# A change to a kernel

A Trainium2 kernel in raw Bass. Each change is traced through the code before it is run; then its result is given, and at the end why.

## The inputs

From the reference program:

~~~python
D_MODEL = 1024
BATCH = 1
SEQ = 512
DEPTH = 1
CTX_LEN = 256
GRID_W = 64
D_MIX = D_MODEL
D_CONV = D_MIX // 2
D_RWKV = D_MIX - D_CONV
RWKV_HEAD = 64
RWKV_HEADS = D_RWKV // RWKV_HEAD
W_LORA = 64
A_LORA = 64
G_LORA = 128
N_DIR = 2
D_FF = ((8 * D_MODEL // 3 + 127) // 128) * 128
PROJ = 3 * D_CONV + 3 * D_RWKV + W_LORA + A_LORA + G_LORA
RMS_EPS = 1e-6
GN_EPS = 64e-5
DECAY_SCALE = math.exp(-0.5)
MIX_WIDTH = D_MODEL
HG_HEADS = 4
HG_DK = 128
HG_DV = 128
HG_KEY_WIDTH = HG_HEADS * HG_DK
HG_VAL_WIDTH = HG_HEADS * HG_DV
HG_CHUNK = 64
ATT_HEADS = 8
ATT_KV_HEADS = 2
ATT_GROUP = ATT_HEADS // ATT_KV_HEADS
ATT_HD = 64
ATT_Q_WIDTH = ATT_HEADS * ATT_HD
ATT_KV_WIDTH = ATT_KV_HEADS * ATT_HD
WINDOW = 128
ATT_BLOCK = 128
HG_COLS = 2 * HG_KEY_WIDTH + 2 * HG_VAL_WIDTH
ATT_COLS = ATT_Q_WIDTH + 2 * ATT_KV_WIDTH
IN_COLS = HG_COLS + ATT_COLS
D_FF_2 = 2816
CONV_W = 3
EPS = 1e-6
_drawn_inputs = setup_inputs
def setup_inputs(seed=0):
    out = dict(first_inputs(seed))
    for name, value in second_inputs(seed + 1).items():
        if name != "x":
            out[name + "_2"] = value
    return out
def setup_inputs(seed=0):
    import zlib
    import numpy as np
    out = dict(_drawn_inputs(seed))
    spreads = {}
    factors = {'ctx': 3.706,
     'c_ctx': 8.0,
     'rw_w_up': 3.573,
     'rw_k_k': 8.0,
     'rw_k_a': 5.677,
     'rw_ln_g': 3.886,
     'rw_ln_b': 8.0,
     'ffn_conv_b': 8.0,
     'b_attn_2': 3.978,
     'hg_norm_w_2': 5.973,
     'sinks_2': 8.0,
     'norm_ffn_w_2': 3.902,
     'conv_b_2': 5.795,
     'final_norm_w_2': 2.865}
    for name, (base, spread) in spreads.items():
        noise = np.random.default_rng([zlib.crc32(name.encode()), seed]).standard_normal(out[name].shape)
        drawn = base * np.exp(spread * noise) if base else spread * noise
        out[name] = __import__('jax').numpy.asarray(drawn.astype(out[name].dtype))
    for name, factor in factors.items():
        out[name] = (out[name] * factor).astype(out[name].dtype)
    return out
~~~

## The kernel

This version passes the check below. Parts that the changes do not touch are left out, as marked.

~~~python
from contextlib import ExitStack
import numpy as np
import concourse.bass as bass
from concourse import mybir
F32 = mybir.dt.float32
F32R = mybir.dt.float32r
U32 = mybir.dt.uint32
ALU = mybir.AluOpType
ACT = mybir.ActivationFunctionType
AX = mybir.AxisListType
P = 128
D = 1024
KB = D // P
TX = 512
TC = 256
# ... lines 16 to 19 left out
GRID_W = 64
GRID_H = TX // GRID_W
# ... lines 22 to 24 left out
HD = 64
L = 64
NJ = 4
NCC, NCX = TC // L, TX // L
NC = NCC + NCX
LEVELS = 6
HC = 128
NH = 4
NB = TX // HC
# ... lines 34 to 56 left out
def constants():
# ... lines 58 to 61 left out
    def both(a):
# ... lines 63 to 79 left out
        before, upto = (t < s, t <= s) if d == 0 else (t > s, t >= s)
# ... lines 81 to 100 left out
STAGES = (("ADA1", 8, 1), ("W_IN", 8, 2), ("W_INB", 1, 3), ("W_INC", 4, 4), ("ADA2", 16, 1), ("W_OUT", 4, 2),
# ... lines 102 to 106 left out
    for _ in range(_slots):
# ... lines 108 to 118 left out
PIECE, FREED = {}, []
_n = 0
for _name, _slots, _per in STAGES:
    PIECE[_name] = _n
    for _ in range(_slots):
# ... lines 124 to 128 left out
def in_pairs(eng, n, body, peel=False):
    first = 0
    if peel:
        body(0, 0)
        body(0, 1)
        first = 1
# ... lines 135 to 139 left out
def two_blocks(nc, xT, ctxT, vec, con, band, w8, w11, lora, gup, outT):
    with ExitStack() as ctx:
# ... lines 142 to 144 left out
        def sem(*names):
            for name in names:
                s[name] = ctx.enter_context(nc.semaphore(name))
        banks = [ctx.enter_context(nc.psum_tensor(f"bank{b}", [P, 512], F32)) for b in range(8)]
# ... lines 149 to 157 left out
        rstd_c = sb("rstd_c", [P, TC])
        NARENA = 41792
# ... lines 160 to 176 left out
        def low_high(name, at, at_high, n, t):
            lo = overlay(f"{name}_lo", at, F32R, n, t)
# ... lines 179 to 187 left out
        ycv = low_high("ycv", at_px, at_n, 4, TX)
        yrw = low_high("yrw", at_s + 6 * 4 * TX, at_px + 4 * TX, 4, TX)
        w_out = pieces("w_out", 0, at_kk)
# ... lines 191 to 203 left out
            def take(self, *shape):
                n = int(np.prod(shape))
                a = self.of[:, self.at:self.at + n]
                self.at += n
                assert self.at <= NARENA, self.at
                names = " ".join(f"d{i}" for i in range(len(shape)))
                return a.rearrange(f"p ({names}) -> p {names}",
                                   **{f"d{i}": n for i, n in enumerate(shape)}) if len(shape) > 1 else a
        def vcol(name, *shape):
            o, w = VEC[name]
            a = v[:, o:o + w]
            if not shape:
                return a
            names = " ".join(f"d{i}" for i in range(len(shape)))
            return a.rearrange(f"p ({names}) -> p {names}", **{f"d{i}": n for i, n in enumerate(shape)})
# ... lines 219 to 225 left out
        def spread(a, *shape):
            return a.unsqueeze(len(a.shape)).broadcast_to([P, *shape])
        ident, ones, headones = kcol("ident"), kcol("ones"), kcol("headones")
# ... lines 229 to 242 left out
        y_conv, rT, g_lo = px[:, 0:4], px[:, 12:16], px[:, 16]
        y_sum, bonus = px[:, 4:8], px[:, 8:12]
# ... lines 245 to 259 left out
        gup_sb = Area(NARENA - 4 * P).take(4 * P)
# ... lines 261 to 266 left out
        class Scan:
# ... lines 268 to 272 left out
            def rest(self, d):
# ... lines 274 to 278 left out
                self.X, self.Y = (AS.take(NJ, L) for _ in range(2))
# ... lines 280 to 285 left out
        for d, sc in enumerate(scans):
            sc.rest(d)
        state_pad = [gates[:, d, 1, 0:2] for d in range(2)]
        unka = AS.take(NJ)
# ... lines 290 to 297 stand in the diff
        pad1 = [a.rearrange("p y x -> p (y x)")[:, 0:TX + 2] for a in pad]
        conv = [A4.take(TX) for _ in range(2)]
        silu = [A4.take(TX) for _ in range(2)]
        tap_w = [A4.take(10) for _ in range(2)]
        h_2 = Area(at_h).take(KB, TX)
        A5 = Area(0)
        qh, kh, vv, g2, aq = (A5.take(4, TX) for _ in range(5))
# ... lines 305 to 307 left out
        Z = [A5.take(NHB * HC) for _ in range(2)]
# ... lines 309 to 319 left out
        small = [[A6.take(4) for _ in range(5)] for _ in range(4)]
# ... lines 321 to 330 left out
            return slice(0 if i else HC, 2 * HC)
        sem("x_in", "ctx_in", "vec_in", "con_in", "con_in2", "lora_in", "ada_in0", "ada_in1", "ada_in2", "slot_in0", "slot_in1")
        sem("product", "taken")
        sem("silu_c", "ada_row", "ada_turned", "mod", "squares", "square_sum", "mean_sq", "root", "root_mm", "sq_acc", "normed")
# ... lines 335 to 341 stand in the diff
            sem(*(f"{n}{d}" for n in per_scan))
        sem("unka", "pad_S")
        sem("pads_clean", "gate_in", "first_tap", "conv", "silu", "val_free")
        sem("masks_in", "lb", "forget", "cum_f", "cum_scan", "keys_hg", "g_silu", "pads2")
        sem("h_d", "h_e", "h_z", "h_mm", "h_s", "h_t", "h_ec", "h_qe", "h_v_mm", "h_v", "h_k_mm", "h_k", "h_ds", "h_S",
            "h_o_mm", "h_o", "h_r_mm", "h_n")
        sem("a_s_mm", "a_ds", "a_p", "a_es", "a_pn", "a_v_mm", "a_v", "a_t_mm", "a_t", "a_o_mm", "a_o")
        sem("mix2", "out")
        sem("dve_step", "act_step", "pool_step")
        class Steps:
            def __init__(self, eng, name):
                self.eng, self.sem, self.n, self.per, self.i = eng, s[name], 0, 0, 0
            def do(self, ins):
                ins.then_inc(self.sem, 1)
                self.n += 1
            def last(self, but=0):
                self.eng.wait_ge(self.sem, self.n - but + self.per * self.i)
# ... lines 359 to 376 left out
        HALVES = (slice(0, HD), slice(HD, P))
# ... lines 378 to 388 left out
        bank = [banks[0:4], banks[4:8]]
# ... lines 390 to 399 left out
        def _(sp):
# ... lines 401 to 410 left out
            def load_stage(name, src, at, begun=0):
                g = SLOT[name]
                _, n, per = next(st for st in STAGES if st[0] == name)
# ... lines 414 to 470 left out
            for k in range(0, KB, 2):
                sp.wait_ge(s["normed"], 8 * KB + k + 2)
# ... lines 473 to 475 left out
        def _(pe):
            mm = nc.tensor.matmul
# ... lines 478 to 481 left out
            def ada_rows(w, out):
# ... lines 483 to 486 left out
                last.then_inc(s["product"], 1)
# ... lines 488 to 500 left out
            def blocks_summed(sums, src, first, last):
                for b, to in enumerate(sums):
                    ins = narrow(to, src[:, P * b:P * b + P], ones[:, 0:1], start=first, stop=last)
# ... lines 504 to 510 left out
            def root_spread(bank, at):
                for b in range(4):
                    last = nc.tensor.transpose(bank[:, P * b:P * b + P], st[:, at + b:at + b + 1].broadcast_to([P, P]), ident)
                last.then_inc(s["root_mm"], 1)
            def of_block(a, k):
                return a[k // 4][:, k % 4, :] if isinstance(a, list) else a[:, k, :]
            def split_product(out, w, n, hi, lo, k0, first, last, when=None):
                for k in range(n):
                    if when is not None:
                        pe.wait_ge(s[when[0]], when[1] + k + 1)
                    for m, (a, b) in enumerate(((0, lo), (1, hi), (0, hi))):
# ... lines 522 to 536 stand in the diff
                q = len(prods)
                def body(i, u):
                    start = isinstance(i, int) and i == 0
                    if start and u == 0 and begun:
                        return
                    if start and u == 0 and normed is not None:
                        pe.wait_ge(s["w_lo"], n0 + 2)
                        if taken > 1:
                            pe.wait_ge(s["taken"], taken)
                        paired_product([banks[c][:, 0:t] for c, (_, _, t) in enumerate(prods)], w_of[name],
                                       *prods[0][1], normed)
                        return
                    for c, (blk, (hi, lo), t) in enumerate(prods):
                        pe.wait_ge(s["w_lo"], 4 * i + n0 + 2 * u + blk + 1)
                        if not start:
                            pe.wait_ge(s["taken"], 2 * q * i + taken + q * u + c + 1 - 2 * q)
                        if before_last and (i, u, c) == (1, 1, 3):
                            pe.wait_ge(s["head_rec"], 1)
                        split_product(banks[(base + q * u + c) % (2 * q)][:, 0:t], w_of[name][blk], KB, hi, lo, 0, True, True)
                if n == 1:
                    body(0, 0)
                elif before_last:
                    body(0, 0)
                    body(0, 1)
                    body(1, 0)
                    before_last()
                    body(1, 1)
                else:
                    in_pairs(pe, n, body, peel=True)
# ... lines 566 to 573 left out
            def ffn_up(name, used, normed, beside=()):
                n0 = PIECE[name]
                def body(i, u):
                    if isinstance(i, int) and i == 0 and u == 0 and not beside:
                        pe.wait_ge(s["w_lo"], n0 + 2)
                        paired_product([banks[c][:, :] for c in range(2)], w_up, hf_hi, hf_lo, normed)
                        return
                    for c in range(2):
                        pe.wait_ge(s["w_lo"], 4 * i + n0 + 2 * u + c + 1)
                        if not (isinstance(i, int) and i == 0):
                            pe.wait_ge(s[("gate_in", "val_free")[c]], 2 * i + used + u - 1)
                        first = isinstance(i, int) and i == 0 and u == 0 and c == 0
# ... lines 586 to 590 left out
            def ffn_down(name, taken, used):
                n0 = PIECE[name]
                def tile(i, m):
# ... lines 594 to 598 left out
                    for half in range(2):
                        pe.wait_ge(s["w_lo"], 4 * i + n0 + 2 * m + half + 1)
# ... lines 601 to 624 left out
            def done(name, d, count):
                if count > 0:
                    pe.wait_ge(s[f"{name}{d}"], count)
# ... lines 628 to 757 left out
            def dx(m, d, l):
# ... lines 759 to 762 left out
                else:
                    done("Y", d, 5 * m + l - 2)
                turn = sc.Y1 if l == 2 else sc.Y
                if l < LEVELS:
                    last = tiles(lambda j, r: bank[d][2][r, 128 + 32 * j:160 + 32 * j], lambda j, r: turn[r, j, :],
                                 lambda j, r: sc.w[r, j, :])
                else:
# ... lines 770 to 775 stand in the diff
                    g = SLOT["ADA2"] + 2 * (n + 1) + u
                    slot_ready(pe, g, 0)
                    ada_rows(slot_view(g).rearrange("p (c k) m -> p c k m", c=2), banks[0][:, 2 * P * u:2 * P * u + 2 * P])
            def ada_select(n):
# ... lines 780 to 784 left out
            both = (0, 1)
            for n in range(-2, NC):
                m, q = n + 1, n + 2
                inv, prep, ada = 0 <= m < NC, q < NC, -1 <= n < 7
                if n >= 0:
                    for d in both:
                        state_in(n, d)
                if inv:
                    for d in both:
                        nx(m, d, 2)
# ... lines 795 to 800 stand in the diff
                if ada:
                    ada_parts(n)
                if 0 <= n < NC - 1:
                    for d in both:
                        state_terms(n, d)
# ... lines 806 to 811 stand in the diff
                if inv:
                    for d in both:
                        dx(m, d, 3)
                if ada:
                    ada_select(n)
# ... lines 817 to 822 stand in the diff
                    for d in both:
                        dx(m, d, 4)
                    for d in both:
                        nx(m, d, 5)
                if prep:
                    scores(q, 0)
                if inv:
                    for d in both:
# ... lines 831 to 833 left out
                if inv:
                    for d in both:
                        nx(m, d, 6)
                    for d in both:
# ... lines 838 to 864 stand in the diff
            root_spread(banks[4], 0)
            ffn_up("UP1", 0, 3 * KB)
            ffn_down("DOWN1", 43, 0)
# ... lines 868 to 883 left out
            pe.wait_ge(s["w_lo"], n_in2 + 2)
            pe.wait_ge(s["taken"], 51)
            paired_product(paired, w_in2, *h2, 4 * KB)
            def in2(t):
                pe.wait_ge(s["w_lo"], n_in2 + t + 1)
# ... lines 889 to 965 left out
            def outputs(hd):
# ... lines 967 to 971 left out
                for n in range(NB):
                    at = slice(HC * n, HC * n + HC)
                    last = mm(banks[2 + hd % 2][:, at], v_tok2[:, hd, at], sT[:, hd, at], start=True, stop=n == 0)
                    if n > 0:
                        last = mm(banks[2 + hd % 2][:, at], S_in[n][:, hd, :], qe[:, hd, at], start=False, stop=True)
                last.then_inc(s["h_o_mm"], 1)
            def output_sums():
# ... lines 979 to 981 left out
                    for n in range(NB):
                        last = narrow(banks[2][:, NB * hd + n:NB * hd + n + 1], sqg[:, hd, HC * n:HC * n + HC], ones[:, 0:1],
                                      start=True, stop=True)
# ... lines 985 to 991 stand in the diff
                    q = NB * hd + n
                    last = nc.tensor.transpose(banks[3 - hd % 2][:, HC * n:HC * n + HC], st2[:, q:q + 1].broadcast_to([P, P]),
                                               ident)
# ... lines 995 to 1020 left out
            def attended(u):
# ... lines 1022 to 1027 left out
                first = 0 if i else 1
# ... lines 1029 to 1034 left out
            def out2_begun(first, last):
                for n in range(first, last):
                    k = MIXED[n]
                    pe.wait_ge(s["normed"], 6 * KB + n + 1)
                    if n == 0:
                        pe.wait_ge(s["h_n"], NH)
                    for c in range(2):
                        for m, (a, b) in enumerate(((0, mx_lo), (1, mx_hi), (0, mx_hi))):
                            ins = mm(banks[2 + c][:, :], w_out2[c][:, a, k, :], of_block(b, k),
                                     start=n == 0 and m == 0, stop=n == KB - 1 and m == 2)
                        if n == KB - 1:
                            ins.then_inc(s["product"], 1)
# ... lines 1047 to 1051 left out
            pe.wait_ge(s["normed"], 6 * KB)
# ... lines 1053 to 1129 left out
        def _(se):
# ... lines 1131 to 1161 left out
            def split_first(name):
                for c in range(2):
                    split_up(name, 0, 0, c)
# ... lines 1165 to 1204 left out
            def take(to, bank, product, **kw):
                se.wait_ge(s["product"], product)
                act_f(to, bank, ACT.Copy, **kw).then_inc(s["taken"], 1)
# ... lines 1208 to 1263 left out
            def done(name, d, count):
                if count > 0:
                    se.wait_ge(s[f"{name}{d}"], count)
# ... lines 1267 to 1269 left out
            def update_out(n, d):
# ... lines 1271 to 1274 left out
                for e, r in enumerate(HALVES):
                    act_f(values(d, n)[r, 1 - e], four(bank[d][3], NJ * L, L)[r], ACT.Copy).then_inc(s[f"gu{d}"], 1)
            def state_padded(n, d):
# ... lines 1278 to 1280 left out
                for e, r in enumerate(HALVES):
                    act_f(state_pad[d][r, e], scans[d].S[r, n % 2], ACT.Copy).then_inc(s[f"Sp{d}"], 1)
            def decay_exps(q):
                for d, sc in enumerate(scans):
# ... lines 1285 to 1289 left out
                    act_f(sc.pe[:, :, at:at + L], sc.cum, ACT.Exp, scale=-DECAY).then_inc(s[f"pe{d}"], 1)
                    act_f(sc.plast[:, q % 3, :], sc.cum[:, :, end], ACT.Exp, scale=-DECAY).then_inc(s[f"pe{d}"], 1)
                for d, sc in enumerate(scans):
                    done("pe", d, 2 * q + 2)
                    act_f(sc.cum, sc.cum, ACT.Exp, scale=DECAY).then_inc(s[f"einv{d}"], 1)
            def tok_out(m, d):
                done("tok_mm", d, m + 1)
                done("ds_mm", d, m)
                act_f(scans[d].tok.rearrange("p j e t -> p (j e t)"), bank[d][1][:, :], ACT.Copy).then_inc(s[f"tok{d}"], 1)
            def first_result(n, d):
                done("y_mm", d, n - NCC + 1)
                at = place(d, n) - TC
                act_f(y_sum[:, :, at:at + L], four(bank[d][0], 0, L), ACT.Copy).then_inc(s[f"y_out{d}"], 1)
            def keys_in(q):
                for d in range(2):
                    done("cum", d, q)
                    for j in range(NJ):
                        ins = act_f(keys_made(d, q)[:, j, :], gates[:, d, 1, place(d, q) // L, j, :], ACT.Identity,
                                    scale=vcol("ka")[:, j:j + 1], bias=unka[:, j:j + 1])
                    ins.then_inc(s[f"kd{d}"], 1)
            se.wait_ge(s["presets"], 8)
            act_f(unka, vcol("ka"), ACT.Copy, scale=-1.0, bias=1.0).then_inc(s["unka"], 1)
            se.wait_ge(s["unka"], 1)
            keys_in(0)
            for n in range(-2, NC):
# ... lines 1315 to 1323 left out
                if q < NC:
                    decay_exps(q)
                if -1 <= n < 7:
                    se.wait_ge(s["product"], DONE[SLOT["ADA2"] + 2 * (n + 1) + 1])
                    act_f(ada_row2.rearrange("p m t -> p (m t)"), banks[0][:, :], ACT.Copy).then_inc(s["ada_row"], 1)
                if 0 <= m < NC - 1:
                    for d in range(2):
                        tok_out(m, d)
                if q + 1 < NC:
                    keys_in(q + 1)
# ... lines 1334 to 1350 stand in the diff
            root(st[:, 0:4])
            split_normed(mod[:, 3 * KB:4 * KB, 0])
            def ffn(first, up, down, taken, name):
                p0 = DONE[SLOT[up] - 1]
                def act_high(j):
                    se.wait_ge(s["val_free"], first + j + 1)
                    return act_hi[:, bass.ds(j, 1), :].rearrange("p a t -> p (a t)")
                def first_tap(i, u):
# ... lines 1359 to 1362 left out
                    act_f(conv[u].rearrange("p (y x) -> p y x", y=GRID_H), pad[u][:, 0:GRID_H, 0:GRID_W], ACT.Identity,
                          scale=tap_w[u][:, 0:1], bias=tap_w[u][:, 9:10]).then_inc(s["first_tap"], 1)
                def body(i, u, last=False):
# ... lines 1366 to 1368 left out
                    if not (start and first == 0):
                        se.wait_ge(s["conv"], first + 2 * i + u - 1)
                    if name == 1:
                        f0 = VEC["fcw"][0] + 10 * (2 * i + u)
                        act_f(tap_w[u], v[:, bass.ds(f0, 10)], ACT.Copy).then_inc(s["first_tap"], 1)
                        se.wait_ge(s["product"], p0 + 4 * i + 2 * u + 1)
                        act_f(pad[u][:, 1:1 + GRID_H, 1:1 + GRID_W],
                              banks[2 * u][:, :].rearrange("p (y x) -> p y x", y=GRID_H),
                              ACT.Copy).then_inc(s["gate_in"], 1)
# ... lines 1378 to 1381 left out
                    if not (start and u == 0):
                        j = 2 * i + u - 1
                        act_f(act_high(j), silu[1 - u], ACT.Copy).then_inc(s["act_hi"], 1)
                    if not last:
                        split_up(up, i + u, 1 - u, 1)
                    se.wait_ge(s["conv"], first + 2 * i + u + 1)
                    if not start:
                        se.wait_ge(s["act_lo"], first + 2 * i + u - 1)
                    act_f(silu[u], conv[u], ACT.Silu).then_inc(s["silu"], 1)
                    if last:
                        act_f(act_high(FB - 1), silu[u], ACT.Copy).then_inc(s["act_hi"], 1)
# ... lines 1393 to 1400 left out
                def tile(i, m, last=False):
# ... lines 1402 to 1407 left out
                    if name == 1:
                        act_f(hf_b[:, mt, :], x[:, mt, :], ACT.Square,
                              scale=vcol("fin")[:, mt]).then_inc(s["squares"], 1)
# ... lines 1411 to 1423 left out
            def taken2(t):
# ... lines 1425 to 1428 left out
                if t < 4:
                    ins = act_f(cum[:, t, :], bank, ACT.Sigmoid)
                elif t < 8:
                    ins = act_f(qh[:, t - 4, :], bank, ACT.Copy, scale=HC ** -0.5)
                elif t < 12:
                    ins = act_f(vv[:, t - 8, :], bank, ACT.Copy)
                elif t < 14:
                    ins = act_f((ak, av)[t - 12], bank, ACT.Identity, bias=bias[:, t - 8:t - 7])
                elif t < 18:
                    ins = act_f(aq[:, t - 14, :], bank, ACT.Identity, bias=bias[:, t - 14:t - 13])
                else:
                    ins = act_f(g2[:, t - 18, :], bank, ACT.Copy)
# ... lines 1441 to 1454 left out
            def softmax(u):
                hi, nm, dsk, den, esk = small[u % 4]
# ... lines 1457 to 1461 left out
            def weights_out(u):
# ... lines 1463 to 1465 left out
                first = 0 if u % NB else 1
                for g in range(2):
                    bank = banks[4 + 2 * (u % 2) + g][:, :]
                    src = bank.rearrange("p (a c t) -> p a c t", a=2, c=2)
                    if first:
                        ins = act_f(pT[u % 2][:, g, :, 1, :], src[:, :, 1, :], ACT.Copy)
                    else:
                        ins = act_f(pT[u % 2][:, g].rearrange("p a c t -> p (a c t)"), bank, ACT.Copy)
# ... lines 1474 to 1583 left out
        def _(pool):
# ... lines 1585 to 1595 left out
            def done(name, d, count):
                if count > 0:
                    pool.wait_ge(s[f"{name}{d}"], count)
# ... lines 1599 to 1680 left out
        def _(dve):
# ... lines 1682 to 1719 left out
            def low_input(low, whole, high):
                split_n[0] += 1
                dve.wait_ge(s["h_hi"], split_n[0])
                V.tensor_tensor(low, whole, high, ALU.subtract).then_inc(s["normed"], 1)
# ... lines 1724 to 1742 left out
            def low_up(name, i, u, c):
                dve.wait_ge(s["w_hi"], 4 * i + PIECE[name] + 2 * u + c + 1)
                w = w_of[name][c]
                V.tensor_tensor(w[:, 1], slot_view(SLOT[name] + u)[:, c * KB:c * KB + KB, :], w[:, 0],
                                ALU.subtract).then_inc(s["w_lo"], 1)
# ... lines 1748 to 1825 left out
            def values_out(c):
                dve.wait_ge(s["pre_mm"], NJ + c + 2)
                turned = banks[6 + c % 2][:, :].rearrange("p (j e t) -> p e j t", j=NJ, e=2)
                for e, r in enumerate(HALVES):
                    if 0 <= c + e < NC:
                        ins = V.tensor_copy((v_c[:, c + e] if c + e < NCC else v_x[:, c + e - NCC])[r, e], turned[r, e])
# ... lines 1832 to 1836 left out
            def done(name, d, count):
                if count > 0:
                    dve.wait_ge(s[f"{name}{d}"], count)
# ... lines 1840 to 1843 left out
            def running_sums(q, d):
                done("bh", d, 2 * q)
                done("kh", d, 2 * q)
                to, gate = flat(scans[d].cum), flat(gates[:, d, 0, place(d, q) // L])
                if d == 1:
                    to, gate = to[:, ::-1], gate[:, ::-1]
                V.tensor_tensor_scan(to, reset, gate, 0.0, ALU.mult, ALU.add).then_inc(s[f"cum{d}"], 1)
            def w_out(m, d, l):
# ... lines 1852 to 1855 left out
            def x_out(m, d, l):
                sc = scans[d]
                done("dx_mm", d, 5 * m + l - 1)
                add = bank[d][2][:, 128:256].rearrange("p (b t) -> p b t", t=1 << l - 1)
# ... lines 1860 to 1873 left out
            def first_level(q, d):
# ... lines 1875 to 1878 left out
                for e, r in enumerate(HALVES):
                    data = sc.nk[:, q % 2, 1 - e, :, 0:L].rearrange("p j (b e) -> p j b e", e=2)[:, :, :, 1 - d]
                    ins = V.copy_predicated(late[r], over(masky1[:, d]).bitcast(U32)[r], data[r])
                ins.then_inc(s[f"Y1{d}"], 1)
# ... lines 1883 to 1901 left out
            def second_result(n, d):
# ... lines 1903 to 1906 left out
                V.tensor_tensor(y, four(bank[d][0], 0, L), y, ALU.add).then_inc(s[f"y_out{d}"], 1)
            both = (0, 1)
            dve.wait_ge(s["gate"], 2 * NJ)
# ... lines 1910 to 1916 left out
            for n in range(-2, NC):
# ... lines 1918 to 1925 left out
                if inv:
                    for d in both:
                        x_out(m, d, 2)
                        x_turned(m, d, 2)
                if 0 <= n < NC - 1:
                    state_out(n)
                if inv:
                    for d in both:
                        w_out(m, d, 3)
                if inv:
                    for d in both:
                        x_out(m, d, 3)
                        x_turned(m, d, 3)
                if ada:
                    at = 16 + 4 * (n + 1)
# ... lines 1941 to 1949 stand in the diff
                    for d in both:
                        x_out(m, d, 4)
                        x_turned(m, d, 4)
                    for d in both:
                        w_out(m, d, 5)
                if prep:
                    scores_out(q, 0)
                if inv:
                    for d in both:
                        x_out(m, d, 5)
                    for d in both:
# ... lines 1961 to 1963 left out
                if inv:
                    for d in both:
                        w_out(m, d, 6)
                if prep:
                    for d in both:
                        first_level(q, d)
                    for d in both:
                        first_turned(q, d)
                if inv:
                    for d in both:
# ... lines 1974 to 2002 stand in the diff
                if gate is None:
                    V.tensor_tensor(xm, bank[:, :], xm, ALU.add).then_inc(s["taken"], 1)
                else:
                    V.scalar_tensor_tensor(xm, bank[:, :], mod[:, bass.ds(gate + m, 1), 0], xm, ALU.mult,
                                           ALU.add).then_inc(s["taken"], 1)
            def residual(name, gate=None, low=None, then=None, base=0):
                p0 = DONE[SLOT[name] - 1]
                def low_part(m):
                    split_n[0] += 1
                    dve.wait_ge(s["h_hi"], split_n[0])
                    V.scalar_tensor_tensor(hf_lo[:, m, :], x[:, m, :], low[:, m:m + 1], hf_hi[:, m, :], ALU.mult,
                                           ALU.subtract).then_inc(s["normed"], 1)
                for j in range(4):
                    for c in range(2):
                        m = 2 * j + c
                        if j < 3:
                            low_up(name, (j + 1) // 2, (j + 1) % 2, c)
                        elif then:
                            low_up(then, 0, 0, c)
                        residual_tile(p0 + m + 1, 0, m, banks[(base + m) % 4], gate)
                        if low is not None and m > 0:
                            low_part(m - 1)
# ... lines 2025 to 2031 stand in the diff
            token_roots()
            for c in range(2):
                low_up("UP1", 0, 0, c)
            root_spread(1)
            norm_split(gain2, mod[:, 3 * KB:4 * KB, 0], r=banks[4][:, :])
            def ffn(first, up, down, taps, per, gate=None, scale=None):
                p0 = DONE[SLOT[up] - 1]
                def body(i, u, last=False):
                    if not last:
                        low_up(up, i + u, 1 - u, 0)
                    else:
                        low_down(down, 0, 0, 0)
                    if scale is not None:
                        dve.wait_ge(s["product"], p0 + 4 * i + 2 * u + 1)
                        V.tensor_tensor(pad1[u][:, 2:2 + TX], banks[2 * u][:, :], scale, ALU.mult).then_inc(s["gate_in"], 1)
                    if first == 0:
                        dve.wait_ge(s["first_tap"], 4 * i + 2 * u + 2)
                    else:
                        dve.wait_ge(s["gate_in"], first + 2 * i + u + 1)
                        dve.wait_ge(s["silu"], first + 2 * i + u - 1)
# ... lines 2052 to 2054 left out
                    dve.wait_ge(s["silu"], first + 2 * i + u + 1)
# ... lines 2056 to 2058 left out
                    dve.wait_ge(s["product"], p0 + 4 * i + 2 * u + 2)
# ... lines 2060 to 2083 left out
            def taps_grid(i, u):
                to = conv[u].rearrange("p (y x) -> p y x", y=GRID_H)
                for n in range(1, 9):
                    if n > 1:
                        steps.last()
                    ins = V.scalar_tensor_tensor(to, pad[u][:, n // 3:n // 3 + GRID_H, n % 3:n % 3 + GRID_W],
# ... lines 2090 to 2092 left out
                ins.then_inc(s["conv"], 1)
            def taps_causal(i, u):
# ... lines 2095 to 2097 left out
                for n in range(1, 3):
                    steps.last()
                    ins = V.scalar_tensor_tensor(conv[u], pad1[u][:, n:n + TX], v[:, bass.ds(f0 + n, 1)], conv[u],
# ... lines 2101 to 2143 left out
            def scale(l):
# ... lines 2145 to 2160 left out
            def states(first, last):
                for n in range(first, last):
# ... lines 2163 to 2166 left out
                    else:
                        dve.wait_ge(s["h_S"], n)
                        for hd in range(NH):
                            ins = V.scalar_tensor_tensor(S_in[n + 1][:, hd, :], S_in[n][:, hd, :],
# ... lines 2171 to 2173 left out
            def masked(u):
                i, jj = u % NB, u // NB
                hi, nm, dsk, den, esk = small[u % 4]
# ... lines 2177 to 2193 left out
            def normalised(u):
                hi, nm, dsk, den, esk = small[u % 4]
# ... lines 2196 to 2336 left out
    w8 = np.concatenate([ada[:16], _tiles(w_in), ada[16:], _tiles(g["w_out"][0]), _tiles(up1),
                         _tiles(w_in2), _tiles(w_out2), _tiles(up2)])
# ... lines 2339 to 2390 left out
~~~

## The check

Each version is built for the chip and then run in the instruction-level simulator with its race detector on. The run must end, and the outputs must be finite and agree with the reference within bounds. A version can fail by a data race, a semaphore race, a deadlock, NaN or inf, wrong values, a read of memory that it has not written, or a refusal by the build. The simulator fills memory that was never written with NaN and refuses most reads of bytes that still belong to an earlier tile.

## Change 1, to the kernel above

~~~diff
--- before.py
+++ after.py
@@ -290,8 +290,12 @@
         ada_row2 = AS.take(4, P)
         assert AV.at <= 9 * TT and AS.at <= NARENA - 4 * P
         A3 = Area(staged + 6144)
-        yst, yc, ysq, y_free, y_free2, y_free3, y_rwkv = (A3.take(4, TX) for _ in range(7))
-        yst = yst[:, 0, 0:8 * NJ].rearrange("p (b j h) -> p b j h", b=4, j=NJ)
+        yst_wide, yc, ysq, y_free, y_free2, y_free3, y_rwkv = (A3.take(4, TX) for _ in range(7))
+        yst_wide = yst_wide.rearrange("p b (j t) -> p b j t", j=NJ)
+        yst = rstd_c[:, 8:8 + 8 * NJ].rearrange("p (b j h) -> p b j h", b=4, j=NJ)
+        gate_gain = rT
+        y_means = [banks[b] for b in (0, 3, 4, 7)]
+        gate_banks = [banks[b] for b in (1, 5, 2, 6)]
         assert (staged, A3.at) == (at_n, at_s + 7 * 4 * TX)
         A4 = Area(0, ffn_sb)
         pad = [A4.take(GRID_H + 2, GRID_W + 2) for _ in range(2)]
@@ -335,7 +339,7 @@
         sem("w_hi", "w_lo", "h_f", "h_hi", "act_hi", "act_lo")
         sem("silu_pad", "head_sq", "head_sum", "head_rec", "head_root", "low_tanh", "conv_ready", "presets", "rkr",
             "z_mm", "gate", "pre_mm", "pre_out")
-        sem("y_mean", "y_centred", "y_root_mm", "g_sig", "gate_mm", "mixed")
+        sem("y_mean", "y_centred", "y_root_mm", "g_sig", "gate_mm", "gate_gain", "gate_bonus", "y_gated", "mixed")
         per_scan = ("cum", "pe", "einv", "kt", "rt", "bh", "kd", "kh", "nk_mm", "nk", "tok_mm", "tok", "Sp",
                     "gu_mm", "gu", "ds_mm", "S", "y_mm", "y_out", "nx_mm", "w", "dx_mm", "X", "Y1", "Y")
         for d in range(2):
@@ -522,15 +526,17 @@
                         ins = mm(out, w[:, a, k, :], of_block(b, k0 + k),
                                  start=first and k == 0 and m == 0, stop=last and k == n - 1 and m == 2)
                 ins.then_inc(s["product"], 1)
+            def paired_block(outs, ws, hi, lo, normed, k):
+                pe.wait_ge(s["normed"], normed + k + 1)
+                for out, w in zip(outs, ws):
+                    for m, (a, b) in enumerate(((0, lo), (1, hi), (0, hi))):
+                        ins = mm(out, w[:, a, k, :], of_block(b, k), start=k == 0 and m == 0,
+                                 stop=k == KB - 1 and m == 2)
+                    if k == KB - 1:
+                        ins.then_inc(s["product"], 1)
             def paired_product(outs, ws, hi, lo, normed):
                 for k in range(KB):
-                    pe.wait_ge(s["normed"], normed + k + 1)
-                    for out, w in zip(outs, ws):
-                        for m, (a, b) in enumerate(((0, lo), (1, hi), (0, hi))):
-                            ins = mm(out, w[:, a, k, :], of_block(b, k), start=k == 0 and m == 0,
-                                     stop=k == KB - 1 and m == 2)
-                        if k == KB - 1:
-                            ins.then_inc(s["product"], 1)
+                    paired_block(outs, ws, hi, lo, normed, k)
             def stage(name, prods, taken, normed=None, before_last=None, base=0, begun=False):
                 n0 = PIECE[name]
                 n = next(st[1] for st in STAGES if st[0] == name)
@@ -770,6 +776,11 @@
                     last = tiles(lambda j, r: bank[d][2][r, 128 + 32 * j:160 + 32 * j], lambda j, r: sc.w6[r, j, :],
                                  lambda j, r: side(sc.Y[r, j, :], l, 1 - d))
                 last.then_inc(s[f"dx_mm{d}"], 1)
+            def gate_products(first, last):
+                pe.wait_ge(s["g_sig"], 1)
+                for j in range(first, last):
+                    mm(gate_banks[j][:, :], gup_sb[:, j * P:(j + 1) * P], g_lo, start=True,
+                       stop=True).then_inc(s["gate_mm"], 1)
             def ada_parts(n):
                 done("nk", 0, 2 * n + 4)
                 for u in range(2):
@@ -795,6 +806,10 @@
                 if n >= 0:
                     for d in both:
                         updates(n, d)
+                if n == NC - 1:
+                    for d in both:
+                        done("Y", d, 5 * NC)
+                    gate_products(2, NJ)
                 if inv:
                     for d in both:
                         dx(m, d, 2)
@@ -806,6 +821,8 @@
                 if inv:
                     for d in both:
                         nx(m, d, 3)
+                if n == NC - 2:
+                    gate_products(0, 1)
                 if 0 <= m < NC - 1:
                     for d in both:
                         turned(m, d)
@@ -817,6 +834,8 @@
                 if n >= NCC:
                     for d in both:
                         results(n, d)
+                if n == NC - 2:
+                    gate_products(1, 2)
                 if inv:
                     for d in both:
                         nx(m, d, 4)
@@ -838,27 +857,36 @@
                         dx(m, d, 6)
             for d in both:
                 pe.wait_ge(s[f"y_out{d}"], NCX)
-            pe.wait_ge(s["g_sig"], 1)
             for j in range(NJ):
-                mm(banks[j][:, :], headones, y_sum[:, j, :], start=True, stop=True).then_inc(s["y_mean"], 1)
-            for j in range(NJ):
-                mm(banks[4 + j][:, :], gup_sb[:, j * P:(j + 1) * P], g_lo, start=True,
-                   stop=True).then_inc(s["gate_mm"], 1)
+                mm(y_means[j][:, :], headones, y_sum[:, j, :], start=True, stop=True).then_inc(s["y_mean"], 1)
+            mixed = ([ycv[0], yrw[0]], [ycv[1], yrw[1]])
+            def out_block(k):
+                paired_block([banks[1 + c][:, :] for c in range(2)], w_out, *mixed, 2 * KB, k)
+            def root_wide(j):
+                pe.wait_ge(s["head_root"], 2 + j)
+                for b in range(4):
+                    last = nc.tensor.transpose(banks[4 + j][:, P * b:P * b + P], yst_wide[:, b, j, :], ident)
+                last.then_inc(s["y_root_mm"], 1)
+            pe.wait_ge(s["w_lo"], PIECE["W_OUT"] + 2)
+            pe.wait_ge(s["gate_gain"], NJ)
+            pe.wait_ge(s["gate_bonus"], NJ)
+            out_block(0)
             for j in range(NJ):
                 pe.wait_ge(s["head_sq"], NJ + j + 1)
                 for b in range(4):
                     last = narrow(banks[0][:, 8 * b + 2 * j:8 * b + 2 * j + 2], ysq[:, j, P * b:P * b + P], headpair,
                                   start=True, stop=True)
             last.then_inc(s["head_sum"], 1)
-            pe.wait_ge(s["head_root"], 2)
-            for j in range(NJ):
-                for b in range(4):
-                    for e, r in enumerate(HALVES):
-                        last = mm(banks[j][r, P * b:P * b + P], yst[:, b, j, e:e + 1].broadcast_to([P, HD]), ident,
-                                  start=True, stop=True)
-                last.then_inc(s["y_root_mm"], 1)
-            pe.wait_ge(s["normed"], 3 * KB)
-            stage("W_OUT", [(c, ([ycv[0], yrw[0]], [ycv[1], yrw[1]]), TX) for c in range(2)], 35)
+            out_block(1)
+            root_wide(0)
+            out_block(2)
+            root_wide(1)
+            out_block(3)
+            root_wide(2)
+            root_wide(3)
+            for k in range(NJ, KB):
+                out_block(k)
+            stage("W_OUT", [(c, mixed, TX) for c in range(2)], 35, base=1, begun=True)
             sum_rest(acc_out, 1)
             sum_last(hf[:, KB - 1, :], 3 * KB)
             pe.wait_ge(s["root"], 3)
@@ -985,7 +1013,7 @@
                 last.then_inc(s["head_sum"], 1)
             def roots_spread(hd):
                 if hd < 2:
-                    pe.wait_ge(s["head_root"], 3)
+                    pe.wait_ge(s["head_root"], 6)
                 else:
                     pe.wait_ge(s["h_n"], hd - 1)
                 for n in range(NB):
@@ -1334,17 +1362,29 @@
                 if NCC <= n < NCC + NCX // 2:
                     for d in range(2):
                         first_result(n, d)
+                if n == NC - 2:
+                    for d in range(2):
+                        done("kh", d, 2 * NC)
+                        done("rt", d, NCX)
+                    for j in range(4):
+                        act_f(ycv[0][:, j, :], y_conv[:, j, :], ACT.Copy).then_inc(s["h_hi"], 1)
+                    split_first("W_OUT")
+            for d in range(2):
+                done("rt", d, NCX)
+            for j in range(NJ):
+                se.wait_ge(s["gate_mm"], j + 1)
+                act_f(gate_gain[:, j, :], gate_banks[j][:, :], ACT.Copy,
+                      scale=vcol("lng")[:, j:j + 1]).then_inc(s["gate_gain"], 1)
             for d in range(2):
                 se.wait_ge(s[f"y_mm{d}"], NCX)
             se.dma_start(x[:, :, :], xT).then_inc(s["x_in"], 16)
-            for j in range(4):
-                act_f(ycv[0][:, j, :], y_conv[:, j, :], ACT.Copy).then_inc(s["h_hi"], 1)
             for j in range(NJ):
                 se.wait_ge(s["y_centred"], j + 1)
                 act_f(ysq[:, j, :], yc[:, j, :], ACT.Square).then_inc(s["head_sq"], 1)
             se.wait_ge(s["head_rec"], 2)
-            act_f(yst, yst, ACT.Sqrt).then_inc(s["head_root"], 1)
-            split_first("W_OUT")
+            for j in range(NJ):
+                act_f(yst_wide[:, :, j, :].rearrange("p b (h t) -> p b h t", t=HD), spread(yst[:, :, j, :], 4, 2, HD),
+                      ACT.Sqrt).then_inc(s["head_root"], 1)
             split_input([yrw[0][:, j, :] for j in range(NJ)], [y_rwkv[:, j, :] for j in range(NJ)], "mixed", 0)
             squares_split("W_OUT", 35, hf)
             split_first("UP1")
@@ -1941,9 +1981,19 @@
                     dve.wait_ge(s["ada_turned"], n + 3)
                     V.tensor_tensor(mod[:, at:at + 4, :], banks[4][:, 0:8].rearrange("p (m c) -> p m c", c=2),
                                     spread(vcol("adab")[:, at:at + 4], 4, 2), ALU.add).then_inc(s["mod"], 1)
+                if n == NC - 1:
+                    for c in range(2):
+                        low_up("W_OUT", 0, 0, c)
+                    for j in range(NJ):
+                        dve.wait_ge(s["gate_mm"], j + 1)
+                        V.scalar_tensor_tensor(bonus[:, j, :], bonus[:, j, :], vcol("lnb")[:, j:j + 1], gate_banks[j][:, :],
+                                               ALU.add, ALU.mult).then_inc(s["gate_bonus"], 1)
                 if n >= NCC + NCX // 2:
                     for d in both:
                         second_result(n, d)
+                if n == NC - 2:
+                    for j in range(4):
+                        low_input(ycv[1][:, j, :], y_conv[:, j, :], ycv[0][:, j, :])
                 if inv:
                     for d in both:
                         w_out(m, d, 4)
@@ -1974,29 +2024,30 @@
                         y_last(m, d)
             for j in range(NJ):
                 dve.wait_ge(s["y_mean"], j + 1)
-                V.scalar_tensor_tensor(yc[:, j, :], banks[j][:, :], -1.0 / HD, y_sum[:, j, :], ALU.mult,
+                V.scalar_tensor_tensor(yc[:, j, :], y_means[j][:, :], -1.0 / HD, y_sum[:, j, :], ALU.mult,
                                        ALU.add).then_inc(s["y_centred"], 1)
+            def y_gated(j):
+                dve.wait_ge(s["y_centred"], j + 1)
+                dve.wait_ge(s["gate_gain"], j + 1)
+                V.tensor_tensor(gate_gain[:, j, :], gate_gain[:, j, :], yc[:, j, :], ALU.mult).then_inc(s["y_gated"], 1)
+            y_gated(0)
             dve.wait_ge(s["head_sum"], 2)
             steps.do(V.tensor_scalar(yst, banks[0][:, 0:8 * NJ].rearrange("p (b j h) -> p b j h", b=4, j=NJ), 1.0 / HD,
                                      GN_EPS, ALU.mult, ALU.add))
             steps.last()
             V.reciprocal(yst, yst).then_inc(s["head_rec"], 1)
+            y_gated(1)
             for j in range(NJ):
                 dve.wait_ge(s["y_root_mm"], j + 1)
-                steps.do(V.scalar_tensor_tensor(yc[:, j, :], yc[:, j, :], vcol("lng")[:, j:j + 1], banks[j][:, :],
-                                                ALU.mult, ALU.mult))
+                dve.wait_ge(s["y_gated"], j + 1)
+                steps.do(V.tensor_tensor(gate_gain[:, j, :], gate_gain[:, j, :], banks[4 + j][:, :], ALU.mult))
+                if j + 2 < NJ:
+                    y_gated(j + 2)
                 steps.last()
-                steps.do(V.scalar_tensor_tensor(yc[:, j, :], yc[:, j, :], vcol("lnb")[:, j:j + 1], bonus[:, j, :],
-                                                ALU.add, ALU.add))
-                steps.last()
-                dve.wait_ge(s["gate_mm"], j + 1)
-                V.tensor_tensor(y_rwkv[:, j, :], banks[4 + j][:, :], yc[:, j, :], ALU.mult).then_inc(s["mixed"], 1)
-            for c in range(2):
-                low_up("W_OUT", 0, 0, c)
-            for j in range(4):
-                low_input(ycv[1][:, j, :], y_conv[:, j, :], ycv[0][:, j, :])
-            for j in range(NJ):
-                low_input(yrw[1][:, j, :], y_rwkv[:, j, :], yrw[0][:, j, :])
+                V.tensor_tensor(y_rwkv[:, j, :], gate_gain[:, j, :], bonus[:, j, :], ALU.add).then_inc(s["mixed"], 1)
+                if j > 0:
+                    low_input(yrw[1][:, j - 1, :], y_rwkv[:, j - 1, :], yrw[0][:, j - 1, :])
+            low_input(yrw[1][:, NJ - 1, :], y_rwkv[:, NJ - 1, :], yrw[0][:, NJ - 1, :])
             def residual_tile(p0, p, m, bank, gate):
                 dve.wait_ge(s["product"], p0 + p)
                 xm = x[:, m, :] if isinstance(m, int) else x[:, bass.ds(m, 1), :].rearrange("p a t -> p (a t)")
@@ -2025,7 +2076,7 @@
                 if low is not None:
                     low_part(KB - 1)
             dve.wait_ge(s["x_in"], 32)
-            residual("W_OUT", gate=2 * KB)
+            residual("W_OUT", gate=2 * KB, base=1)
             steps.do(V.scalar_tensor_tensor(gain2[:, :], mod[:, 4 * KB:5 * KB, 0], 1.0, vcol("n2"), ALU.add,
                                             ALU.mult))
             steps.last()
~~~

### Trace

1. Hunks in order.
- Buffers: `yst` moves to `rstd_c[:, 8:40]`. `yst_wide` takes the old A3 slot. `gate_gain` aliases `rT` (`px[:, 12:16]`). `y_means` are banks 0, 3, 4, 7 and `gate_banks` are banks 1, 5, 2, 6.
- Semaphores: `gate_gain`, `gate_bonus` and `y_gated` are added.
- PE: `paired_product` is split into `paired_block`. `gate_products` runs inside the scan loop. The tail interleaves `out_block` with `root_wide`. `stage("W_OUT")` gets `base=1, begun=True`. The later `head_root` wait goes from 3 to 6.
- ACT: the ycv split and `split_first` move to n = NC-2. The `gate_gain` copies are new. The Sqrt becomes four wide ones.
- DVE: `low_up` and `gate_bonus` move to n = NC-1, and the ycv `low_input` to n = NC-2. The final chain is rewritten, and `residual` gets `base=1`.

2. Shapes of the root path. `yst_wide[:, :, j, :]` is [P,4,128], viewed as [P,4,2,64]. `spread(yst[:, :, j, :], 4, 2, HD)` is [P,4,2] broadcast to [P,4,2,64]. They match. `root_wide(j)` transposes [128 tokens, 128 channels] into `banks[4 + j]` columns 128b to 128b+127, so rows 0 to 63 carry head 0, as the old HALVES matmuls did. A transpose overwrites, with SBUF in and PSUM out, so the operands are legal. `yst` is 32 of 256 columns. Whether `st` shares `rstd_c` lies in left-out lines.

3. Algebra. Old: ((yc·lng·root) + lnb + bonus)·gate. New: `gate_gain` = gate·lng, then ·yc, then ·root, plus (bonus+lnb)·gate. These are equal. The per-partition scalars are `vcol("lng")[:, j:j + 1]` on ACT and `vcol("lnb")[:, j:j + 1]` on DVE. Values agree.

4. `head_root` counts. One earlier increment, then four wide roots: 2, 3, 4, 5. `root_wide(j)` waits 2+j. The next root makes 6, and `roots_spread` waits 6. The count is consistent.

5. Does `out_block` wait for the right low parts? NC is 12. Four ycv `low_input` raise `normed` from 16 to 20, four yrw raise it to 24. `paired_block` waits 16+k+1, so k=0 waits 17, k=4 waits 21, k=7 waits 24. The h_hi order on ACT (four ycv, then four yrw) equals the `split_n` order on DVE. Satisfied.

6. Can DVE block at n=10? `low_input(ycv...)` waits on ACT's end of n=10. ACT there has `update_out`, state padding and the waits `kh` 24 and `rt` 8. The printed PE loop issues `updates(10)` before `dx(m, d, 2)`, and DVE has issued `state_out(10)` already. Nothing printed in ACT's iteration needs DVE's level 4, so no cycle appears.

7. Can DVE block at n=11? It waits `gate_mm` 3 and 4. PE issues those after `updates(11)` and `done("Y", d, 60)`. Y's last increments are `y_last` at m=11, on DVE at n=10, so they precede the wait. `second_result(11)` comes later and PE does not need it first. There is no deadlock.

8. Are the gate banks free when PE writes? Bank 1 is `bank[0][1]`, filled among others by `turned` up to m=10, which `tok_out` reads. At n=10, m=11, so no `turned` runs. `state_terms(10)` precedes the product; its wait on `tok` is left out. Bank 5 likewise. Banks 2 and 6 are `bank[d][2]`, and the `Y` 60 wait follows their last readers.

9. Banks reused in the tail. `out_block` writes banks 1 and 2 after `gate_gain` 4 and `gate_bonus` 4. Head sums use bank 0 after `head_sq` 5, which implies the mean in bank 0 was read. `root_wide` writes 4 to 7 after `head_sq` 8 (banks 4, 7) and both gate counts (5, 6).
The stage then goes: u=1 takes `(1 + 2 + c) % 4`, banks 3 and 0. Bank 0's sums were read before `head_root`. At i=1, u=0 it is banks 1 and 2 with `taken` 4+35+0+c+1-4 = 36+c. `residual` reads `banks[(1 + m) % 4]`: m=0 bank 1, m=2 bank 3, m=3 bank 0, m=7 bank 0. Agreement throughout.

10. Early overlays. `ycv[0]` at `at_n` and `w_out` at 0 and `at_kk` are written after `kh` and `rt`. What else lives there is left out, so nothing more can be settled. `gate_gain` over `rT` follows `done("rt", d, NCX)`. `ycv[1]` at `at_px` is `y_conv` in place, with equal indices.

11. The rewritten DVE chain. `y_gated(j)` waits `y_centred` and `gate_gain`. The root product waits `y_root_mm` and `y_gated`, then `steps.last()` precedes the add. `low_input` of j-1 waits h_hi, which follows `mixed`. Each same-engine dependency has its wait.

12. Now the two readers of the gate banks. ACT: `se.wait_ge(s["gate_mm"], j + 1)`, then `act_f(gate_gain[:, j, :], gate_banks[j][:, :], ACT.Copy, ...)`. DVE: `dve.wait_ge(s["gate_mm"], j + 1)`, then `scalar_tensor_tensor(bonus..., gate_banks[j][:, :], ...)`. Is anything between them ordered?
ACT does not wait on `gate_bonus`, and DVE does not wait on `gate_gain` here. DVE's preceding `low_up` waits only on `w_hi` from ACT's n=10, before both reads. So for each j the two reads of all 128 partitions of one bank are unordered.

13. Could timing keep them apart? For j=2, bank 2, DVE's j=0 and j=1 reads may already be over, and ACT's likewise, so both can start when `gate_mm` reaches 3. The Trainium skill's PSUM page says two different engines on one bank and quadrant at once raise `PSUM_COLLISION`, explicitly including a ScalarE read with a VectorE read, with wrong data for the readers. Before the change only DVE read these gate banks. The reads being harmless as plain data does not remove the bank conflict.

14. Weighing. The counts, shapes, bank reuse and values hold, and no deadlock is visible. Left-out lines leave some doubt over the overlays at `at_n` and 0. The one fault the printed lines show is the unordered ACT and DVE access to `gate_banks[j]`, met near the end of the scan. The forecast is a PSUM bank conflict reported as a race. The doubt is whether the detector counts a pair of reads.

Verdict before the run: it fails with a data race (chance of passing: 42 in 100).

### Result

The version failed with a data race.

~~~text
PsumBankConflict: PSUM bank conflict (core 0): Activation READ(bank1) and the earlier DVE READ(bank1) both use PSUM bank 1, partitions 0-31, and nothing orders them: the earlier instruction is DVE instruction #666 and engine Activation is only synchronized with DVE instructions through #663.
Prior Instruction I-13210 : DVE TensorScalarPtr wait:S[gate_mm]>=1 out=[dt.float32@arena_set+11008:[[41792, 128], [1, 512]]] in=[dt.float32@arena_set+11008:[[41792, 128], [1, 512]], dt.float32@v_set+132:[[491, 128], [1, 1]], dt.float32@bank1_set:[[512, 128], [1, 512]]] op0=AluOpType.add reverse0=False op1=AluOpType.mult reverse1=False apply_transpose=False is_tensor_scalar_addr=False is_scalar_tensor_tensor=True is_tensor_tensor_scan=False negate_second_output=False  update:S[gate_bonus]++1
Current Instruction I-10233 : ACT Activation wait:S[gate_mm]>=1 out=[dt.float32@arena_set+13056:[[41792, 128], [1, 512]]] in=[dt.float32@bank1_set:[[512, 128], [1, 512]], 0, dt.float32@v_set+128:[[491, 128], [1, 1]], 0] func=ActivationFunctionType.Copy  update:S[gate_gain]++1
~~~

## Trying a fix

Steps 12 and 13 found this fault: DVE instruction #666 and Activation I-10233 both read bank 1 after `gate_mm` >= 1, while Activation knows DVE only through #663. A repair must order the two reads of every gate bank. `gate_bonus` already counts the DVE reads, so ACT can wait on it.

~~~diff
--- before.py
+++ after.py
@@ -1374,4 +1374,5 @@
             for j in range(NJ):
                 se.wait_ge(s["gate_mm"], j + 1)
+                se.wait_ge(s["gate_bonus"], j + 1)
                 act_f(gate_gain[:, j, :], gate_banks[j][:, :], ACT.Copy,
                       scale=vcol("lng")[:, j:j + 1]).then_inc(s["gate_gain"], 1)
~~~

Each ACT read of `gate_banks[j]` now follows the DVE read of that bank, for all four banks. DVE makes those reads at n = 11 without waiting on `gate_gain`, and its `low_up` needs only ACT's n = 10 work, so no cycle is visible. All `gate_bonus` increments come from DVE in order. The remaining risk is a later overlay fault in left-out lines that the first message hid, so a pass is likely but not sure. Chance of passing: 77 in 100.

The patched version passed the check.

The pass confirms that the order now holds for all four gate banks and that the hunks after ACT's first read show no other fault in this check; the patched version was not run on a chip. The patch cures the fault. It gives up the overlap of ACT's read of a gate bank with DVE's read of it, and leaves the `gate_mm` wait redundant. No hunk was tested alone.

## Why change 1 failed

The Trainium skill's PSUM page decides the case: two engines in one bank and quadrant at once collide, a ScalarE read with a VectorE read included. It reports wrong read data and an error status as measured on trn2, so a run on a chip would be at fault whenever the reads overlap (not run). Before the change the gate product had one reader, DVE's multiply, so its wait on `gate_mm` was enough.

The trace in hindsight. The forecast was right. Step 12 decided it, and step 13 brought the rule on reads against reads. Step 13's "only DVE read these gate banks" is true of the old gate product, in `banks[4 + j]`, but not of the banks themselves: ACT's `tok_out` reads `bank[d][1]`, banks 1 and 5, in the scan. The finding does not depend on it. Its example is j = 2; the message reports j = 0. The result settles step 14's doubt: the checker does count a pair of reads. The patched version's pass bears out, in the simulator, the overlays left open in steps 2 and 10. Steps 6 and 8 also leaned on left-out lines.

To carry over. When a change lets two engines access the same PSUM bank and quadrant, two reads included, look for a wait, or a chain of waits, that orders the two accesses against each other; a shared wait on the producing matmul orders neither against the other.
